# A change to a kernel

A Trainium2 kernel in raw Bass. Each change is traced through the code before it is run; then its result is given, and at the end why.

## The inputs

From the reference program:

~~~python
D_MODEL = 1024
BATCH = 1
SEQ = 1024
DEPTH = 1
CHUNK = 64
HEAD_DIM = 64
SB_HEADS = D_MODEL // 4 // HEAD_DIM
SB_WIDTH = SB_HEADS * HEAD_DIM
SB_BLOCK = 128
LRU_WIDTH = D_MODEL // 2
LRU_BLOCKS = 8
LRU_BLOCK_DIM = LRU_WIDTH // LRU_BLOCKS
LRU_C = 8.0
CONV_WIDTH = 4
SWA_HEADS = D_MODEL // 4 // HEAD_DIM
SWA_KV_HEADS = 2
SWA_GROUP = SWA_HEADS // SWA_KV_HEADS
SWA_WIDTH = SWA_HEADS * HEAD_DIM
SWA_KV_WIDTH = SWA_KV_HEADS * HEAD_DIM
WINDOW = 128
WINDOW_CHUNKS = WINDOW // CHUNK
REL_BUCKETS = 32
REL_MAX_DIST = 128
D_MIX = SB_WIDTH + LRU_WIDTH + SWA_WIDTH
D_IN = 3 * SB_WIDTH + 2 * LRU_WIDTH + SWA_WIDTH + 2 * SWA_KV_WIDTH
D_FF = 4 * D_MODEL
EPS = 1e-6
NEG_INF = -1e30
kernel_name = "hymba_style_sb_rglru_swa_encoder"
_drawn_inputs = setup_inputs
def setup_inputs(seed: int = 0) -> dict:
    key = jax.random.key(seed)
    ks = jax.random.split(key, 20)
    f32 = jnp.float32
    L = DEPTH
    def nrm(k, shape, scale):
        return jax.random.normal(k, shape, f32) * scale
    def gain(k, shape):
        return 1.0 + 0.05 * jax.random.normal(k, shape, f32)
    a0 = jax.random.uniform(ks[10], (L, LRU_WIDTH), f32, 0.9, 0.999)
    return {
        "x": jax.random.normal(ks[0], (BATCH, SEQ, D_MODEL), f32),
        "g_pre_mix": gain(ks[1], (L, D_MODEL)),
        "w_in": nrm(ks[2], (L, D_MODEL, D_IN), D_MODEL ** -0.5),
        "conv_w": nrm(ks[3], (L, CONV_WIDTH, LRU_WIDTH), CONV_WIDTH ** -0.5),
        "conv_b": nrm(ks[4], (L, LRU_WIDTH), 0.01),
        "lru_wa": nrm(ks[5], (L, LRU_BLOCKS, LRU_BLOCK_DIM, LRU_BLOCK_DIM), LRU_BLOCK_DIM ** -0.5),
        "lru_ba": nrm(ks[6], (L, LRU_WIDTH), 0.01),
        "lru_wx": nrm(ks[7], (L, LRU_BLOCKS, LRU_BLOCK_DIM, LRU_BLOCK_DIM), LRU_BLOCK_DIM ** -0.5),
        "lru_bx": nrm(ks[8], (L, LRU_WIDTH), 0.01),
        "lru_lambda": jnp.log(a0) - jnp.log1p(-a0),
        "swa_sinks": nrm(ks[9], (L, SWA_HEADS), 0.5),
        "rel_bias": nrm(ks[11], (REL_BUCKETS, SWA_HEADS), 0.5),
        "g_group": gain(ks[12], (L, D_MIX)),
        "w_out": nrm(ks[13], (L, D_MIX, D_MODEL), D_MIX ** -0.5),
        "g_post_mix": gain(ks[14], (L, D_MODEL)),
        "g_pre_mlp": gain(ks[15], (L, D_MODEL)),
        "w_ff_in": nrm(ks[16], (L, D_MODEL, D_FF), D_MODEL ** -0.5),
        "w_ff_out": nrm(ks[17], (L, D_FF, D_MODEL), D_FF ** -0.5),
        "g_post_mlp": gain(ks[18], (L, D_MODEL)),
    }
def setup_inputs(seed=0):
    import zlib
    import numpy as np
    out = dict(_drawn_inputs(seed))
    spreads = {}
    factors = {'lru_ba': 41.591, 'lru_bx': 29.392, 'swa_sinks': 200.0}
    for name, (base, spread) in spreads.items():
        noise = np.random.default_rng([zlib.crc32(name.encode()), seed]).standard_normal(out[name].shape)
        drawn = base * np.exp(spread * noise) if base else spread * noise
        out[name] = __import__('jax').numpy.asarray(drawn.astype(out[name].dtype))
    for name, factor in factors.items():
        out[name] = (out[name] * factor).astype(out[name].dtype)
    return out
~~~

## The kernel

This version passes the check below. Parts that the changes do not touch are left out, as marked.

~~~python
import math
from contextlib import ExitStack
import numpy as np
import concourse.bass as bass
from concourse import mybir
F32 = mybir.dt.float32
F32R = mybir.dt.float32r
U32 = mybir.dt.uint32
ALU = mybir.AluOpType
ACT = mybir.ActivationFunctionType
AX_X = mybir.AxisListType.X
P = 128
BANK = 512
S = 1024
D = 1024
HEAD = 64
CHUNK = 64
DFF = 4 * D
LRU_TILES = 4
# ... lines 20 to 24 left out
SCALE = 1.0 / math.sqrt(HEAD)
GELU_C = 2.0 * math.sqrt(2.0 / math.pi)
TOK = S // P
KD = D // P
HALVES = S // BANK
GRANULE = 256
IN_COLS = [768, 1024, 1280, 1536, 0, 256, 512, 1792, 2048]
N_IN = len(IN_COLS)
OUT_K = 4
N_OUT = 4
FF_STEP = 512
N_STEPS = DFF // FF_STEP
G0 = N_IN + N_OUT
# ... lines 38 to 47 left out
def encoder_layer(nc, x, g_pre_mix, w_in, conv_w, conv_b, lru_wa, lru_ba, lru_wx, lru_bx,
# ... lines 49 to 52 left out
    with ExitStack() as ctx:
        K = 1024
        base = (nc.sbuf_base + 31) // 32 * 32
        ACT_AT, W_AT, STAGE_AT, Y_AT, X_AT, WORK_AT, CONST_AT = (
# ... lines 57 to 59 left out
        def at(name, shape, offset, dt=F32):
            return nc.alloc_sbuf_tensor_at(name, shape, dt, offset=offset)
# ... lines 62 to 65 left out
        def sem(name):
            return ctx.enter_context(nc.semaphore(name))
        act_hi = at("act_hi", [P, KD, S], ACT_AT, F32R)
        act_lo = at("act_lo", [P, KD, S], ACT_AT + 32 * K, F32R)
        vtok = at("vtok", [P, TOK, 256], ACT_AT)
        cvtok = at("cvtok", [P, TOK, P], ACT_AT + 8 * K)
        cvshift = at("cvshift", [P, TOK, P], ACT_AT + 12 * K)
# ... lines 73 to 82 stand in the diff
        junk_tail = at("junk_tail", [P, D], ACT_AT + 32 * K)
        w_hi = at("w_hi", [P, 2, 2048], W_AT, F32R)
# ... lines 85 to 87 left out
        xr = at("xr", [P, 10, S], X_AT)
        f_hi = at("f_hi", [P, OUT_K, S], X_AT, F32R)
        f_lo = at("f_lo", [P, OUT_K, S], X_AT + 16 * K, F32R)
        relu = at("relu", [P, 2, S], X_AT + 32 * K)
        work = at("work", [P, 6, S], WORK_AT)
        f_sq = at("f_sq", [P, 2, S], WORK_AT)
        ident = const("ident", P)
# ... lines 95 to 97 left out
        g_pre_mix_c = const("g_pre_mix_c", KD)
        g_pre_mlp_c = const("g_pre_mlp_c", KD)
        g_group_c = const("g_group_c", KD)
# ... lines 101 to 116 left out
        rstd = const("rstd", 3 * TOK)
# ... lines 118 to 123 left out
        rel_row = work[0:4, 1, 0:REL_SPAN + 1]
        flip = work[0:CHUNK, 3, 0:P]
# ... lines 126 to 132 stand in the diff
        gate_w_zero, gate_w_loaded = sem("gate_w_zero"), sem("gate_w_loaded")
        rel_summed, rel_copied, rel_stored, rel_back = (
            sem("rel_summed"), sem("rel_copied"), sem("rel_stored"), sem("rel_back"))
        band_ready, band_copied = sem("band_ready"), sem("band_copied")
# ... lines 137 to 143 left out
        proj_ready, proj_copied = sem("proj_ready"), sem("proj_copied")
# ... lines 145 to 149 left out
        v_turned, v_copied, cv_shifted = sem("v_turned"), sem("v_copied"), sem("cv_shifted")
        win_scores, win_max, win_exp, win_probs = (
            sem("win_scores"), sem("win_max"), sem("win_exp"), sem("win_probs"))
        win_turned, win_pt, win_out, win_copied = (
# ... lines 154 to 161 stand in the diff
            sem("mix_hi"), sem("mix_lo"))
        y_ready, y_added = sem("y_ready"), sem("y_added")
        xb_loaded = [sem(f"xb_loaded{i}") for i in range(2)]
# ... lines 165 to 181 left out
        sv_t = [y[:, 4, :], y[:, 5, :]]
        cq_t = [y[:, 6, :], y[:, 7, :]]
        ck_t, cv_t = xr[:, 8, :], xr[:, 9, :]
        o_t = [work[:, 0, :], work[:, 1, :], *[xr[:, 4 + c, :] for c in range(LRU_TILES)],
               work[:, 2, :], work[:, 3, :]]
        def w_slot(t, slot, kind):
            v = t[:, slot, :]
            return (v.rearrange("p (k n) -> p k n", k=KD) if kind == "in"
# ... lines 190 to 195 stand in the diff
            return 4 * g + 3 + n
        def slot_free(eng, g, q=None, m=None):
# ... lines 198 to 208 left out
        SB = [(p, half, j, max(0, P * j - BANK * half))
              for p in range(2) for half in range(HALVES)
              for j in reversed(range(4 * (half + 1)))]
        def first_of_chain(s):
            return s == 0 or SB[s][:2] != SB[s - 1][:2]
        def last_of_chain(s):
            return s == len(SB) - 1 or SB[s][:2] != SB[s + 1][:2]
        def chain_of(s):
            return 2 * SB[s][0] + SB[s][1]
        def diagonal(s):
            return SB[s][2] * P >= SB[s][1] * BANK
        def masked(eng, s, raw, on_diagonal):
            if diagonal(s):
# ... lines 222 to 229 stand in the diff
                if not (isinstance(piece, int) and piece < 2):
                    sp.wait_ge(w_lo_ready, piece - 1)
                sp.dma_start(dst, src).then_inc(stage_loaded[slot], 16)
# ... lines 233 to 237 left out
            def load_out(g, w, rows, col):
                for s in range(2):
                    half_granule(stage[:, s, :].rearrange("p (k n) -> p k n", k=2),
                                 w[bass.ds(rows[s], 2 * P), col:col + BANK]
                                 .rearrange("(k p) n -> p k n", p=P), 2 * g + s, s)
# ... lines 243 to 247 left out
            for g in range(2, N_IN):
                load_in(g, w_in[0], IN_COLS[g])
                if g == 2:
                    sp.wait_ge(rel_copied, 1)
                    sp.dma_start(rel_dram, rel_row).then_inc(rel_stored, 16)
                    sp.wait_ge(rel_stored, 16)
                    sliding = bass.AP(rel_dram.tensor, 0, [[1, CHUNK], [REL_SPAN + 1, 4], [1, P]])
                    sp.dma_start(rel_slide, sliding).then_inc(rel_back, 16)
# ... lines 256 to 262 stand in the diff
            sp.wait_ge(mix_lo, KD)
# ... lines 264 to 270 stand in the diff
            load_in(G0 + 1, w_ff_in[0], GRANULE)
            for i in range(TOK):
                sp.wait_ge(h_ready, i + 1)
                sp.dma_start(h_dram[P * i:P * (i + 1), :], y[:, i, :]).then_inc(h_stored, 16)
# ... lines 275 to 287 left out
            sp.wait_ge(hid_ready, 8 * N_STEPS)
            sp.dma_start(h_back[:, :, :], h_dram.rearrange("(i p) d -> p i d", p=P))\
                .then_inc(h_loaded, 16)
            for i in range(TOK):
# ... lines 292 to 298 stand in the diff
            def after(ins):
                n[0] += 1
                ins.then_inc(pool_step, 1)
                pool.wait_ge(pool_step, n[0])
# ... lines 303 to 315 left out
            for c in range(LRU_TILES):
                g = xr[:, 4 + c, :]
                poly = work[:, 4, :]
                pool.wait_ge(proj_copied, tile_copied(2 + c // 2, c % 2))
                if c:
                    pool.wait_ge(gelu_used, c)
# ... lines 322 to 330 stand in the diff
                return nc.gpsimd.affine_select(out=t, in_=t, compare_op=ALU.is_gt, fill=0.0,
                                               base=0, pattern=[[0, 2], [1, P]],
                                               channel_multiplier=-1)
            def weights_mask(s):
                if diagonal(s):
                    b, c0 = s % 2, SB[s][3]
# ... lines 337 to 357 stand in the diff
                pool.wait_ge(y_scaled, i + 1)
# ... lines 359 to 367 left out
        def _(pe):
# ... lines 369 to 416 left out
            def token_major(slot, a_hi, a_lo, s, ks, bank, first=0, last=OUT_K - 1):
                whi, wlo = w_slot(w_hi, slot, "out"), w_slot(w_lo, slot, "out")
                for k in ks:
                    toks = slice(P * s, P * (s + 1))
                    mm = three_passes(ps[:, bank, :],
                                      (a_hi[:, k, toks], a_lo[:, k, toks]),
                                      (whi[:, k, :], wlo[:, k, :]), k == first, k == last)
                return mm
# ... lines 425 to 455 left out
            def group_sums(grp, bank, squares):
                tiles = GROUPS[grp]
                pe.wait_ge(grp_sq, sum(len(x) for x in GROUPS[:grp + 1]))
                for n in range(len(tiles)):
                    for i in range(TOK):
                        mm = nc.tensor.matmul(ps[:, bank, i:i + 1],
                                              squares[n][:, P * i:P * (i + 1)], ones[:, :],
# ... lines 463 to 487 stand in the diff
                    i, e = divmod(c, 2)
                    lo = max(0, CHUNK * (c - 1))
                    off = P - min(P, CHUNK * (c + 1) - lo)
                    mm = nc.tensor.matmul(
                        ps[CHUNK * e:CHUNK * (e + 1), b + i // 4,
                           P * (i % 4) + off:P * (i % 4 + 1)],
                        qt[rows, CHUNK * c:CHUNK * (c + 1)], ck_t[rows, lo:CHUNK * (c + 1)],
                        start=True, stop=True)
# ... lines 496 to 501 stand in the diff
                    mm = nc.tensor.transpose(ps[:, 4 + i // 4, P * (i % 4):P * (i % 4 + 1)],
                                             swa_p[:, h % 2, i, :], ident[:, :])
                mm.then_inc(win_turned, 1)
            def window_out(h):
# ... lines 506 to 511 left out
                for c in range(2 * TOK):
                    i, e = divmod(c, 2)
                    v = cvtok if e else cvshift
                    mm = nc.tensor.matmul(
                        ps[HEAD * (h % 2):HEAD * (h % 2 + 1), 6 + i // 4,
                           P * (i % 4) + CHUNK * e:P * (i % 4) + CHUNK * (e + 1)],
                        v[:, i, HEAD * kv:HEAD * (kv + 1)],
# ... lines 519 to 528 stand in the diff
                if s < 2:
# ... lines 530 to 532 left out
                for a in range(2):
                    rows = slice(HEAD * a, HEAD * (a + 1))
                    mm = nc.tensor.matmul(ps[:, 2 * (s % 2) + a, c0:],
                                          sk_t[p][rows, P * j:P * (j + 1)],
                                          sq_t[p][rows, BANK * half + c0:BANK * (half + 1)],
# ... lines 538 to 606 stand in the diff
                    if first and a == 0:
# ... lines 608 to 638 left out
        def _(act):
            n_step = [0]
            def after(ins):
                n_step[0] += 1
                ins.then_inc(act_step, 1)
                act.wait_ge(act_step, n_step[0])
            def split_hi(g, slot, q=None, m=None):
                slot_free(act, g, q, m)
                for s in range(2):
                    act.wait_ge(stage_loaded[s], 16 * (g + 1))
                    nc.scalar.copy(w_hi[:, slot, 1024 * s:1024 * (s + 1)], stage[:, s, :])\
                        .then_inc(w_hi_ready, 1)
# ... lines 651 to 672 left out
            def group_rsqrt(grp):
                cols = slice(TOK * grp, TOK * (grp + 1))
                act.wait_ge(grp_var, grp + 1)
                after(nc.scalar.activation(ln_var[:, cols], var[:, cols], ACT.Ln))
                nc.scalar.activation(rs0[:, cols], ln_var[:, cols], ACT.Exp, scale=-0.5)\
                    .then_inc(grp_rs0, 1)
            def round_inputs(first, half, gain):
                for k in range(KD):
                    t = first + KD * half + k
                    act.wait_ge(xt_ready, t + 1)
# ... lines 683 to 693 stand in the diff
                                 (lam_c, lru_lambda)):
                    act.dma_start(dst[:, :], src[0].rearrange("(c p) -> p c", p=P))\
                        .then_inc(consts_loaded, 16)
# ... lines 697 to 702 left out
            for m, w in enumerate((lru_wa, lru_wx)):
                for blk in range(2 * LRU_TILES):
                    r = HEAD * (blk % 2)
# ... lines 706 to 712 stand in the diff
            for i in range(4):
# ... lines 714 to 762 left out
            act.wait_ge(v_turned, 1)
            nc.scalar.preload_act_table_set("natural_log_exp_and_others")
            for b in range(4):
# ... lines 766 to 773 stand in the diff
                nc.scalar.activation(swa_p[:, b], swa_p[:, b], ACT.Exp).then_inc(win_exp, 1)
# ... lines 775 to 782 stand in the diff
                nc.scalar.copy(swa_pt[:, h % 2].rearrange("p i k -> p (i k)"),
                               ps[:, 4:6, :].rearrange("p b n -> p (b n)")).then_inc(win_pt, 1)
                if h % 2:
# ... lines 786 to 798 stand in the diff
                                     ps[:, 2 * (s % 2):2 * (s % 2) + 2, c0:], ACT.Exp)\
                    .then_inc(w_raw, 1)
# ... lines 801 to 808 stand in the diff
                act.wait_ge(z_abs, s + 1)
                after(nc.scalar.activation(e, e, ACT.Exp))
                nc.scalar.activation(e, e, ACT.Ln, bias=1.0).then_inc(sp_ln, 1)
                if s:
# ... lines 813 to 834 stand in the diff
            for j in range(4):
                act.wait_ge(y_added, banks_out(3) + 4 * (j + 1))
# ... lines 837 to 874 left out
        def _(dve):
            n_step = [0]
            def after(ins):
                n_step[0] += 1
                ins.then_inc(dve_step, 1)
                dve.wait_ge(dve_step, n_step[0])
            def split_lo(g, slot):
                for s in range(2):
                    dve.wait_ge(w_hi_ready, 2 * g + s + 1)
                    cols = slice(1024 * s, 1024 * (s + 1))
                    nc.vector.tensor_tensor(w_lo[:, slot, cols], stage[:, s, :],
                                            w_hi[:, slot, cols].bitcast(F32), ALU.subtract)\
                        .then_inc(w_lo_ready, 1)
# ... lines 888 to 899 left out
            def group_variance(grp, bank):
                cols = slice(TOK * grp, TOK * (grp + 1))
                dve.wait_ge(grp_sum, grp + 1)
                nc.vector.tensor_scalar(var[:, cols], ps[:, bank, 0:TOK],
                                        1.0 / (P * len(GROUPS[grp])), EPS, ALU.mult, ALU.add)\
                    .then_inc(grp_var, 1)
            def group_rsqrt(grp):
                dve.wait_ge(grp_rs0, grp + 1)
                after(newton(slice(TOK * grp, TOK * (grp + 1))))
            def rest_inputs(first, half, gain):
                for k in range(KD):
                    t = first + KD * half + k
                    dve.wait_ge(u_hi_ready, t + 1)
                    toks = slice(BANK * half, BANK * (half + 1))
                    nc.vector.scalar_tensor_tensor(
# ... lines 915 to 926 stand in the diff
            after(nc.vector.tensor_scalar(neg_decay_c[:, :], decay_c[:, :], -LRU_C, None, ALU.mult))
            nc.vector.tensor_scalar(decay_c[:, :], decay_c[:, :], LRU_C, None,
                                    ALU.mult).then_inc(lam_done, 1)
# ... lines 930 to 932 left out
            def convolution(c):
# ... lines 934 to 943 left out
                for lag in range(1, CONV_WIDTH):
                    after(ins)
                    ins = nc.vector.scalar_tensor_tensor(
# ... lines 947 to 969 left out
            def copy_scaled(g, half, n):
# ... lines 971 to 980 left out
                for dst, rows in parts:
                    ins = nc.vector.scalar_tensor_tensor(out=dst, in0=src[rows, :], scalar=scale,
# ... lines 983 to 985 left out
            for g in range(N_IN):
# ... lines 987 to 994 left out
                if 2 <= g < 2 + LRU_TILES:
# ... lines 996 to 1008 stand in the diff
                m = m_row[:, TOK * b:TOK * (b + 1)]
# ... lines 1010 to 1028 left out
            def window_norm(h):
# ... lines 1030 to 1033 left out
                after(nc.vector.tensor_reduce(d, s, AX_X, ALU.add))
                after(nc.vector.tensor_tensor(d, d, sink_e[:, TOK * b:TOK * (b + 1)], ALU.add))
# ... lines 1036 to 1081 stand in the diff
                                               in1=row_g, op0=ALU.mult, op1=ALU.mult)\
                    .then_inc(inc, 1)
            def norm_pair(j, ready, inc):
# ... lines 1085 to 1117 stand in the diff
            rest_inputs(2 * KD, 1, g_pre_mlp_c)
            dve.wait_ge(rs_row_ready, 2)
# ... lines 1120 to 1186 left out
~~~

## The check

Each version is built for the chip and then run in the instruction-level simulator with its race detector on. The run must end, and the outputs must be finite and agree with the reference within bounds. A version can fail by a data race, a semaphore race, a deadlock, NaN or inf, wrong values, a read of memory that it has not written, or a refusal by the build. The simulator fills memory that was never written with NaN and refuses most reads of bytes that still belong to an earlier tile.

## Change 1, to the kernel above

~~~diff
--- before.py
+++ after.py
@@ -73,10 +73,13 @@
         sb_e = at("sb_e", [P, 2, 2, BANK], ACT_AT + 16 * K)
         sb_l = at("sb_l", [P, 2, 2, BANK], ACT_AT + 24 * K)
         sb_w = at("sb_w", [P, 2, 2, BANK], ACT_AT + 32 * K)
-        neg_tri = at("neg_tri", [P, P], ACT_AT + 60 * K)
-        neg_ones = at("neg_ones", [P, P], ACT_AT + 61 * K)
+        neg_raw = at("neg_raw", [P, 2, P], ACT_AT + 8 * K)
+        neg_tri = at("neg_tri", [P, P], ACT_AT + 9 * K, F32R)
+        neg_ones = at("neg_ones", [P, P], ACT_AT + 9 * K + 512, F32R)
         x_again = at("x_again", [P, 4, D], ACT_AT + 16 * K)
-        sb_later = at("sb_later", [P, 2, BANK], ACT_AT + 40 * K)
+        sb_hi = at("sb_hi", [P, 2, 2, BANK], ACT_AT + 40 * K, F32R)
+        sb_lo = at("sb_lo", [P, 2, 2, BANK], ACT_AT + 24 * K, F32R)
+        y_early = at("y_early", [P, 4, D], ACT_AT + 48 * K)
         swa_p = at("swa_p", [P, 2, TOK, P], ACT_AT + 44 * K)
         swa_pt = at("swa_pt", [P, 2, TOK, P], ACT_AT + 52 * K)
         h_back = at("h_back", [P, TOK, D], ACT_AT)
@@ -126,7 +129,7 @@
         rel_slide = work[0:CHUNK, 2, 0:4 * P].rearrange("p (h k) -> p h k", h=4)
         ps = ctx.enter_context(nc.psum_tensor("ps", [P, 8, BANK], F32))
         x_loaded = [sem(f"x_loaded{i}") for i in range(2)]
-        consts_loaded = sem("consts_loaded")
+        gain_loaded, consts_loaded = sem("gain_loaded"), sem("consts_loaded")
         stage_loaded = [sem(f"stage_loaded{i}") for i in range(2)]
         w_hi_ready, w_lo_ready = sem("w_hi_ready"), sem("w_lo_ready")
         tables_ready, flip_ready = sem("tables_ready"), sem("flip_ready")
@@ -154,8 +157,11 @@
             sem("win_turned"), sem("win_pt"), sem("win_out"), sem("win_copied"))
         z_ready, z_abs, sp_ln, log_raw, log_masked = (
             sem("z_ready"), sem("z_abs"), sem("sp_ln"), sem("log_raw"), sem("log_masked"))
-        expo_ready, later_ready, w_raw, w_masked, pv_done, o_copied = (
-            sem("expo_ready"), sem("later_ready"), sem("w_raw"), sem("w_masked"),
+        log_hi, log_lo, carry_ready, carry_added, neg_ready = (
+            sem("log_hi"), sem("log_lo"), sem("carry_ready"), sem("carry_added"),
+            sem("neg_ready"))
+        expo_ready, w_raw, w_masked, pv_done, o_copied = (
+            sem("expo_ready"), sem("w_raw"), sem("w_masked"),
             sem("pv_done"), sem("o_copied"))
         grp_sq, grp_sum, grp_var, grp_rs0, mix_hi, mix_lo = (
             sem("grp_sq"), sem("grp_sum"), sem("grp_var"), sem("grp_rs0"),
@@ -190,6 +196,11 @@
                     else v.rearrange("p (k n) -> p k n", k=OUT_K))
         GROUPS = ((2, 3, 4, 5), (6, 7), (0, 1))
         Y0 = 6 * TOK
+        N_EARLY = 9
+        def bank_out(n):
+            return 5 if n < N_EARLY else 4 + n % 4
+        def early(s):
+            return max(0, N_EARLY * (s - 2) // (len(SB) - 2))
         def banks_out(n):
             return TOK * (n if n <= 2 else 2 * n - 2)
         def tile_copied(g, n):
@@ -222,8 +233,11 @@
                 eng.wait_ge(on_diagonal, sum(diagonal(r) for r in range(s + 1)))
             else:
                 eng.wait_ge(raw, s + 1)
-        def summed(s):
+        def carries(s):
             return sum(not last_of_chain(r) for r in range(s + 1))
+        def adds(s):
+            return sum(not first_of_chain(r) for r in range(s + 1))
+        SPLIT_STEP = next((s for s in range(len(SB)) if early(s) >= TOK), len(SB))
         @block.sync
         def _(sp):
             def half_granule(dst, src, piece, slot):
@@ -256,7 +270,8 @@
             for n in range(2):
                 load_out(N_IN + n, w_out[0], (2 * P, 4 * P), 512 * n)
             load_out(N_IN + 2, w_out[0], (6 * P, 0), 0)
-            sp.wait_ge(y_ready, 1)
+            load_out(N_IN + 3, w_out[0], (6 * P, 0), 512)
+            sp.wait_ge(expo_ready, len(SB))
             for i in range(4):
                 sp.dma_start(x_again[:, i, :], x[0, P * i:P * (i + 1), :])\
                     .then_inc(xb_loaded[0], 16)
@@ -264,7 +279,6 @@
             for i in range(4):
                 sp.dma_start(work[:, i, :], x[0, P * (i + 4):P * (i + 5), :])\
                     .then_inc(xb_loaded[1], 16)
-            load_out(N_IN + 3, w_out[0], (6 * P, 0), 512)
             sp.wait_ge(grp_var, 3)
             sp.dma_start(work[:, 4, :], g_post_mix.partition_broadcast(P)).then_inc(rows_loaded, 16)
             load_in(G0, w_ff_in[0], 0)
@@ -292,7 +306,7 @@
                 sp.wait_ge(out_ready, i + 1)
                 sp.dma_start(out[0, P * i:P * (i + 1), :], y[:, i, :]).then_inc(out_stored, 16)
             sp.wait_ge(out_stored, 16 * TOK)
-        N_CONST_LOADS = 11
+        N_CONST_LOADS = 10
         @block.gpsimd
         def _(pool):
             n = [0]
@@ -322,9 +336,9 @@
                 after(nc.gpsimd.tensor_tensor(poly, g, g, ALU.mult))
                 after(nc.gpsimd.tensor_scalar(poly, poly, 0.044715, 1.0, ALU.mult, ALU.add))
                 nc.gpsimd.tensor_tensor(poly, poly, g, ALU.mult).then_inc(gelu_poly, 1)
-            pool.wait_ge(v_turned, 2)
-            after(nc.gpsimd.memset(neg_ones[:, :], -1.0))
-            nc.gpsimd.affine_select(out=neg_tri[:, :], in_=neg_ones[:, :], compare_op=ALU.is_ge,
+            pool.wait_ge(win_out, 4)
+            after(nc.gpsimd.memset(neg_raw[:, 1, :], -1.0))
+            nc.gpsimd.affine_select(out=neg_raw[:, 0, :], in_=neg_raw[:, 1, :], compare_op=ALU.is_ge,
                                     fill=0.0, base=0, pattern=[[-1, P]],
                                     channel_multiplier=1).then_inc(tables_ready, 1)
             def keep_before(t):
@@ -337,21 +351,11 @@
                     pool.wait_ge(w_raw, s + 1)
                     keep_before(sb_w[:, b, :, c0:c0 + P]).then_inc(w_masked, 1)
             for s, (p, half, j, c0) in enumerate(SB):
-                b = s % 2
-                if first_of_chain(s):
-                    if s:
-                        pool.wait_ge(expo_ready, s)
-                    after(nc.gpsimd.memset(sb_later[:, :, :], 0.0))
                 if diagonal(s):
                     pool.wait_ge(log_raw, s + 1)
-                    keep_before(sb_l[:, b, :, c0:c0 + P]).then_inc(log_masked, 1)
+                    keep_before(sb_l[:, s % 2, :, c0:c0 + P]).then_inc(log_masked, 1)
                 if s:
                     weights_mask(s - 1)
-                if not last_of_chain(s):
-                    masked(pool, s, log_raw, log_masked)
-                    pool.wait_ge(expo_ready, s + 1)
-                    nc.gpsimd.tensor_tensor(sb_later[:, :, c0:], sb_later[:, :, c0:],
-                                            sb_l[:, b, :, c0:], ALU.add).then_inc(later_ready, 1)
             weights_mask(len(SB) - 1)
             for i in range(TOK):
                 pool.wait_ge(xb_loaded[i // 4], 64)
@@ -463,25 +467,25 @@
                                               start=n == 0 and i == 0, stop=n == len(tiles) - 1,
                                               skip_group_check=True)
                 mm.then_inc(grp_sum, 1)
-            pe.wait_ge(proj_copied, 4 * N_IN)
-            group_sums(0, 2, [xr[:, c, :] for c in range(4)])
-            for i in range(TOK):
-                for a in range(2):
-                    mm = nc.tensor.transpose(ps[:, 4 + i // 2, 256 * (i % 2) + P * a:
-                                                256 * (i % 2) + P * (a + 1)],
-                                             sv_t[a][:, P * i:P * (i + 1)], ident[:, :])
-            mm.then_inc(v_turned, 1)
-            for i in range(TOK):
-                mm = nc.tensor.transpose(ps[:, i // 4, P * (i % 4):P * (i % 4 + 1)],
-                                         cv_t[:, P * i:P * (i + 1)], ident[:, :])
-            mm.then_inc(v_turned, 1)
+            def turn_v():
+                for i in range(TOK):
+                    for a in range(2):
+                        mm = nc.tensor.transpose(ps[:, 4 + i // 2, 256 * (i % 2) + P * a:
+                                                    256 * (i % 2) + P * (a + 1)],
+                                                 sv_t[a][:, P * i:P * (i + 1)], ident[:, :])
+                mm.then_inc(v_turned, 1)
+                for i in range(TOK):
+                    mm = nc.tensor.transpose(ps[:, 2 + i // 4, P * (i % 4):P * (i % 4 + 1)],
+                                             cv_t[:, P * i:P * (i + 1)], ident[:, :])
+                mm.then_inc(v_turned, 1)
             def window_scores(h):
                 kv, qt = h // 2, cq_t[h % 2]
                 rows = slice(HEAD * kv, HEAD * (kv + 1))
                 b = 2 * (h % 2)
-                pe.wait_ge(v_copied, 6)
+                if h == 0:
+                    pe.wait_ge(proj_copied, 4 * N_IN)
                 if h == 1:
-                    pe.wait_ge(grp_var, 1)
+                    pe.wait_ge(v_copied, 6)
                 if h >= 2:
                     pe.wait_ge(win_max, h - 1)
                 for c in range(2 * TOK):
@@ -496,6 +500,8 @@
                 mm.then_inc(win_scores, 1)
             def window_turn(h):
                 pe.wait_ge(win_probs, h + 1)
+                if h == 0:
+                    pe.wait_ge(grp_var, 1)
                 if h >= 1:
                     pe.wait_ge(win_pt, h)
                 for i in range(TOK):
@@ -519,10 +525,13 @@
                         swa_pt[:, h % 2, i, CHUNK * e:CHUNK * (e + 1)], start=True, stop=True)
                 mm.then_inc(win_out, 1)
             window_scores(0)
+            turn_v()
+            window_scores(1)
+            group_sums(0, 4, [xr[:, c, :] for c in range(4)])
             for h in range(4):
-                if h < 3:
-                    window_scores(h + 1)
                 window_turn(h)
+                if h < 2:
+                    window_scores(h + 2)
                 window_out(h)
             def scores(s):
                 p, half, j, c0 = SB[s]
@@ -538,69 +547,90 @@
                                           start=True, stop=False, skip_group_check=True)
                 mm.then_inc(z_ready, 1)
             def exponents(s):
-                p, half, j, c0 = SB[s]
-                masked(pe, s, log_raw, log_masked)
-                if not first_of_chain(s):
-                    pe.wait_ge(later_ready, summed(s - 1))
+                c0 = SB[s][3]
+                pe.wait_ge(log_lo, s + 1)
                 for a in range(2):
-                    bank = ps[:, 2 * (s % 2) + a, :]
-                    first = first_of_chain(s)
-                    mm = nc.tensor.matmul(bank[:, c0:], neg_tri[:, :], sb_l[:, s % 2, a, c0:],
-                                          start=False, stop=first, skip_group_check=True)
-                    if not first:
-                        c1 = SB[s - 1][3]
-                        mm = nc.tensor.matmul(bank[:, c1:], neg_ones[:, :], sb_later[:, a, c1:],
-                                              start=False, stop=True, skip_group_check=True)
+                    for part in (sb_hi, sb_lo):
+                        mm = nc.tensor.matmul(ps[:, 2 * (s % 2) + a, c0:], neg_tri[:, :],
+                                              part[:, s % 2, a, c0:], start=False,
+                                              stop=part is sb_lo, skip_group_check=True)
                 mm.then_inc(expo_ready, 1)
+            def carry(s):
+                c0 = SB[s][3]
+                if adds(s):
+                    pe.wait_ge(carry_added, adds(s))
+                elif s == 0:
+                    pe.wait_ge(win_copied, 2)
+                for a in range(2):
+                    for part in (sb_hi, sb_lo):
+                        mm = nc.tensor.matmul(ps[:, 6 + a, c0:], neg_ones[:, :],
+                                              part[:, s % 2, a, c0:],
+                                              start=first_of_chain(s) and part is sb_hi,
+                                              stop=part is sb_lo, skip_group_check=True)
+                mm.then_inc(carry_ready, 1)
             def weighted(s):
                 p, half, j, c0 = SB[s]
                 masked(pe, s, w_raw, w_masked)
                 if first_of_chain(s):
-                    if chain_of(s) >= 2:
-                        pe.wait_ge(o_copied, chain_of(s) - 1)
+                    if chain_of(s):
+                        pe.wait_ge(o_copied, chain_of(s))
                     else:
                         pe.wait_ge(win_pt, 4)
                 for a in range(2):
                     mm = nc.tensor.matmul(
-                        ps[HEAD * a:HEAD * (a + 1), 4 + chain_of(s) % 2, c0:],
+                        ps[HEAD * a:HEAD * (a + 1), 4, c0:],
                         vtok[:, j, P * p + HEAD * a:P * p + HEAD * (a + 1)],
                         sb_w[:, s % 2, a, c0:], start=first_of_chain(s),
                         stop=last_of_chain(s), skip_group_check=True)
                 mm.then_inc(pv_done, 1)
+            def recurrent_out(n):
+                g, s = divmod(n, TOK)
+                if s == 0:
+                    pe.wait_ge(w_lo_ready, 2 * (N_IN + g + 1))
+                if n == 0:
+                    pe.wait_ge(mix_lo, 4)
+                    pe.wait_ge(grp_var, 2)
+                elif n < N_EARLY:
+                    pe.wait_ge(y_added, n)
+                elif n < N_EARLY + 4:
+                    if n == N_EARLY:
+                        pe.wait_ge(y_added, N_EARLY)
+                        pe.wait_ge(carry_added, adds(len(SB) - 1))
+                    if bank_out(n) == 4:
+                        pe.wait_ge(o_copied, 4)
+                else:
+                    pe.wait_ge(y_added, n - 3)
+                token_major((N_IN + g) % 2, f_hi, f_lo, s, range(OUT_K), bank_out(n))\
+                    .then_inc(y_ready, 1)
             scores(0)
-            pe.wait_ge(tables_ready, 2)
+            pe.wait_ge(neg_ready, 2)
             for s in range(len(SB)):
                 if s + 1 < len(SB):
                     scores(s + 1)
+                if s and not last_of_chain(s - 1):
+                    carry(s - 1)
                 exponents(s)
                 if s:
                     weighted(s - 1)
                 if s == 1:
-                    pe.wait_ge(win_copied, 2)
-                    group_sums(1, 6, [work[:, 4, :], work[:, 5, :]])
+                    group_sums(1, 5, [work[:, 4, :], work[:, 5, :]])
+                for n in range(early(s), early(s + 1)):
+                    recurrent_out(n)
             weighted(len(SB) - 1)
-            for g in range(N_OUT):
+            for n in range(N_EARLY, 2 * TOK):
+                recurrent_out(n)
+            group_sums(2, 0, [work[:, 4, :], work[:, 5, :]])
+            for g in range(2, N_OUT):
                 slot = (N_IN + g) % 2
                 pe.wait_ge(w_lo_ready, 2 * (N_IN + g + 1))
-                pe.wait_ge(mix_lo, 4 * (g // 2 + 1))
+                pe.wait_ge(mix_lo, KD)
                 for s in range(TOK):
-                    n = banks_out(g) + (s if g < 2 else 2 * s)
-                    if n == 0:
-                        pe.wait_ge(grp_var, 2)
-                        pe.wait_ge(o_copied, 4)
-                    elif n >= 4:
-                        pe.wait_ge(y_added, n - 3)
-                    if g < 2:
-                        token_major(slot, f_hi, f_lo, s, range(OUT_K), 4 + n % 4)\
+                    n = banks_out(g) + 2 * s
+                    for part in range(2):
+                        pe.wait_ge(y_added, n + part - 3)
+                        token_major(slot, act_hi, act_lo, s, (2 * part, 2 * part + 1),
+                                    bank_out(n + part), first=2 * part, last=2 * part + 1)\
                             .then_inc(y_ready, 1)
-                        continue
-                    token_major(slot, act_hi, act_lo, s, (0, 1), 4 + n % 4, last=1)\
-                        .then_inc(y_ready, 1)
-                    pe.wait_ge(y_added, n - 2)
-                    token_major(slot, act_hi, act_lo, s, (2, 3), 4 + (n + 1) % 4, first=2)\
-                        .then_inc(y_ready, 1)
-                if g == 0:
-                    group_sums(2, 0, [work[:, 4, :], work[:, 5, :]])
             def mlp_step(q, first):
                 for a in range(2):
                     g = G0 + 4 * q + a
@@ -683,11 +713,13 @@
                     nc.scalar.activation(act_hi[:, k, BANK * half:BANK * (half + 1)],
                                          ps[:, 4 + t % 4, :], ACT.Copy, scale=gain[:, k:k + 1])\
                         .then_inc(u_hi_ready, 1)
+            with nc.allow_non_contiguous_dma(reason="one element a partition"):
+                act.dma_start(g_pre_mix_c[:, :], g_pre_mix[0].rearrange("(k p) -> p k", p=P))\
+                    .then_inc(gain_loaded, 16)
             act.dma_start(onehot_c, onehot).then_inc(consts_loaded, 16)
             act.dma_start(rel_c[0:REL_BUCKETS, :], rel_bias).then_inc(consts_loaded, 16)
             with nc.allow_non_contiguous_dma(reason="small vectors of one element a partition"):
-                for dst, src in ((g_pre_mix_c, g_pre_mix), (g_pre_mlp_c, g_pre_mlp),
-                                 (g_group_c, g_group)):
+                for dst, src in ((g_pre_mlp_c, g_pre_mlp), (g_group_c, g_group)):
                     act.dma_start(dst[:, :], src[0].rearrange("(k p) -> p k", p=P))\
                         .then_inc(consts_loaded, 16)
                 for dst, src in ((conv_b_c, conv_b), (ba_c, lru_ba), (bx_c, lru_bx),
@@ -706,7 +738,7 @@
                     act.dma_start(gate_w[r:r + HEAD, m, blk // 2, r:r + HEAD], w[0, blk])\
                         .then_inc(gate_w_loaded, 16)
             nc.scalar.preload_act_table_set("natural_log_exp_and_others")
-            act.wait_ge(consts_loaded, 16 * N_CONST_LOADS)
+            act.wait_ge(gain_loaded, 16)
             round_inputs(0, 0, g_pre_mix_c)
             split_hi(0, 0)
             act.wait_ge(eps_ready, 1)
@@ -766,8 +798,7 @@
                 nc.scalar.copy(vtok[:, 2 * b:2 * b + 2, :], ps[:, 4 + b, :]).then_inc(v_copied, 1)
             act.wait_ge(v_turned, 2)
             for b in range(2):
-                nc.scalar.copy(cvtok[:, 4 * b:4 * b + 4, :], ps[:, b, :]).then_inc(v_copied, 1)
-            group_rsqrt(0)
+                nc.scalar.copy(cvtok[:, 4 * b:4 * b + 4, :], ps[:, 2 + b, :]).then_inc(v_copied, 1)
             def window_exp(h):
                 b = h % 2
                 act.wait_ge(win_max, h + 1)
@@ -775,8 +806,10 @@
                 nc.scalar.activation(sink_e[:, TOK * b:TOK * (b + 1)],
                                      m_row[:, TOK * b:TOK * (b + 1)], ACT.Exp, scale=-1.0,
                                      bias=sink_c[:, h:h + 1]).then_inc(win_exp, 1)
+            window_exp(0)
+            window_exp(1)
+            group_rsqrt(0)
             for h in range(4):
-                window_exp(h)
                 act.wait_ge(win_turned, h + 1)
                 if h >= 2:
                     act.wait_ge(win_out, h - 1)
@@ -786,13 +819,20 @@
                     act.wait_ge(win_out, h + 1)
                     nc.scalar.copy(o_t[6 + h // 2], ps[:, 6:8, :].rearrange("p b n -> p (b n)"))\
                         .then_inc(win_copied, 1)
+                if h < 2:
+                    window_exp(h + 2)
+                nc.scalar.activation(f_hi[:, h, :], o_t[2 + h], ACT.Copy,
+                                     scale=g_group_c[:, 2 + h:3 + h]).then_inc(mix_hi, 1)
             act.wait_ge(win_copied, 2)
             for n in range(2):
                 nc.scalar.activation(work[:, 4 + n, :], o_t[6 + n], ACT.Square)\
                     .then_inc(grp_sq, 1)
             def weights_exp(s):
                 c0 = SB[s][3]
-                act.wait_ge(expo_ready, s + 1)
+                if first_of_chain(s):
+                    act.wait_ge(expo_ready, s + 1)
+                else:
+                    act.wait_ge(carry_added, adds(s))
                 if s >= 2:
                     act.wait_ge(pv_done, s - 1)
                 nc.scalar.activation(sb_w[:, s % 2, :, c0:],
@@ -801,8 +841,16 @@
             def output_copy(s):
                 p, half = SB[s][:2]
                 act.wait_ge(pv_done, s + 1)
-                nc.scalar.copy(o_t[p][:, BANK * half:BANK * (half + 1)],
-                               ps[:, 4 + chain_of(s) % 2, :]).then_inc(o_copied, 1)
+                nc.scalar.copy(o_t[p][:, BANK * half:BANK * (half + 1)], ps[:, 4, :])\
+                    .then_inc(o_copied, 1)
+            def round_log(s):
+                c0 = SB[s][3]
+                masked(act, s, log_raw, log_masked)
+                nc.scalar.copy(sb_hi[:, s % 2, :, c0:], sb_l[:, s % 2, :, c0:])\
+                    .then_inc(log_hi, 1)
+            act.wait_ge(tables_ready, 2)
+            for t, dst in enumerate((neg_tri, neg_ones)):
+                nc.scalar.copy(dst[:, :], neg_raw[:, t, :]).then_inc(neg_ready, 1)
             for s in range(len(SB)):
                 c0 = SB[s][3]
                 e = sb_e[:, s % 2, :, c0:]
@@ -813,22 +861,21 @@
                     weights_exp(s - 1)
                 if s >= 2 and last_of_chain(s - 2):
                     output_copy(s - 2)
+                round_log(s)
                 if s == 4:
                     group_rsqrt(1)
-                if s % 2 and s // 2 in range(1, 1 + LRU_TILES):
-                    k = s // 2 - 1
-                    nc.scalar.activation(f_hi[:, k, :], o_t[2 + k], ACT.Copy,
-                                         scale=g_group_c[:, 2 + k:3 + k]).then_inc(mix_hi, 1)
+                if s == SPLIT_STEP:
+                    split_hi(N_IN + 2, N_IN % 2)
             weights_exp(len(SB) - 1)
             output_copy(len(SB) - 1)
-            act.wait_ge(grp_var, 2)
             act.wait_ge(o_copied, 4)
-            for n in range(2):
-                nc.scalar.activation(work[:, 4 + n, :], o_t[n], ACT.Square).then_inc(grp_sq, 1)
             for n, k in enumerate((6, 7, 0, 1)):
                 nc.scalar.activation(act_hi[:, n, :], o_t[k], ACT.Copy,
                                      scale=g_group_c[:, k:k + 1]).then_inc(mix_hi, 1)
-            split_hi(N_IN + 2, N_IN % 2)
+            for n in range(2):
+                nc.scalar.activation(work[:, 4 + n, :], o_t[n], ACT.Square).then_inc(grp_sq, 1)
+            if SPLIT_STEP == len(SB):
+                split_hi(N_IN + 2, N_IN % 2)
             group_rsqrt(2)
             split_hi(N_IN + 3, (N_IN + 1) % 2)
             split_hi(G0, G0 % 2)
@@ -915,12 +962,13 @@
                         out=act_lo[:, k, toks], in0=ps[:, 4 + t % 4, :], scalar=gain[:, k:k + 1],
                         in1=act_hi[:, k, toks].bitcast(F32), op0=ALU.mult, op1=ALU.subtract)\
                         .then_inc(u_lo_ready, 1)
+            dve.wait_ge(gain_loaded, 16)
+            rest_inputs(0, 0, g_pre_mix_c)
+            split_lo(0, 0)
             dve.wait_ge(consts_loaded, 16 * N_CONST_LOADS)
             nc.vector.tensor_scalar(lam_t[:, :].bitcast(U32), lam_c[:, :].bitcast(U32), SIGN, None,
                                     ALU.bitwise_or).then_inc(lam_abs, 1)
             after(nc.vector.tensor_scalar(decay_c[:, :], lam_c[:, :], -1.0, 0.0, ALU.mult, ALU.max))
-            rest_inputs(0, 0, g_pre_mix_c)
-            split_lo(0, 0)
             rsqrt(slice(0, TOK), 1)
             dve.wait_ge(lam_ln, 1)
             after(nc.vector.tensor_tensor(decay_c[:, :], decay_c[:, :], lam_t[:, :], ALU.add))
@@ -996,13 +1044,13 @@
                     convolution(g - 2)
                 copy_scaled(g, 1, 1)
                 split_lo(g + 2, g % 2)
-            group_variance(0, 2)
-            dve.wait_ge(v_copied, 6)
-            nc.vector.memset(cvshift[0:CHUNK, 0, :], 0.0).then_inc(cv_shifted, 1)
-            nc.vector.tensor_copy(cvshift[0:CHUNK, 1:TOK, :], cvtok[CHUNK:P, 0:TOK - 1, :])\
-                .then_inc(cv_shifted, 1)
-            nc.vector.tensor_copy(cvshift[CHUNK:P, :, :], cvtok[0:CHUNK, :, :])\
-                .then_inc(cv_shifted, 1)
+            def shift_v():
+                dve.wait_ge(v_copied, 6)
+                nc.vector.memset(cvshift[0:CHUNK, 0, :], 0.0).then_inc(cv_shifted, 1)
+                nc.vector.tensor_copy(cvshift[0:CHUNK, 1:TOK, :], cvtok[CHUNK:P, 0:TOK - 1, :])\
+                    .then_inc(cv_shifted, 1)
+                nc.vector.tensor_copy(cvshift[CHUNK:P, :, :], cvtok[0:CHUNK, :, :])\
+                    .then_inc(cv_shifted, 1)
             def window_max(h):
                 b = h % 2
                 s = swa_p[:, b]
@@ -1036,46 +1084,77 @@
                 after(nc.vector.reciprocal(d, d))
                 nc.vector.tensor_tensor(s, s, d.unsqueeze(2).to_broadcast([P, TOK, P]),
                                         ALU.mult).then_inc(win_probs, 1)
+            def rest_group(n, k, hi, lo, at_k):
+                dve.wait_ge(mix_hi, n + 1)
+                nc.vector.scalar_tensor_tensor(
+                    out=lo[:, at_k, :], in0=o_t[k], scalar=g_group_c[:, k:k + 1],
+                    in1=hi[:, at_k, :].bitcast(F32), op0=ALU.mult, op1=ALU.subtract)\
+                    .then_inc(mix_lo, 1)
+            window_max(0)
+            shift_v()
+            window_max(1)
+            group_variance(0, 4)
             for h in range(4):
-                window_max(h)
                 window_norm(h)
+                if h == 0:
+                    group_rsqrt(0)
+                if h < 2:
+                    window_max(h + 2)
+                rest_group(h, h + 2, f_hi, f_lo, h)
             def minus_abs(s):
                 c0 = SB[s][3]
                 dve.wait_ge(z_ready, s + 1)
                 nc.vector.tensor_scalar(sb_e[:, s % 2, :, c0:].bitcast(U32),
                                         ps[:, 2 * (s % 2):2 * (s % 2) + 2, c0:].bitcast(U32),
                                         SIGN, None, ALU.bitwise_or).then_inc(z_abs, 1)
-            def rest_group(n, k, hi, lo, at_k):
-                dve.wait_ge(mix_hi, n + 1)
-                nc.vector.scalar_tensor_tensor(
-                    out=lo[:, at_k, :], in0=o_t[k], scalar=g_group_c[:, k:k + 1],
-                    in1=hi[:, at_k, :].bitcast(F32), op0=ALU.mult, op1=ALU.subtract)\
-                    .then_inc(mix_lo, 1)
+            def recurrent_row(n):
+                g, s = divmod(n, TOK)
+                dve.wait_ge(y_ready, n + 1)
+                dst = (y_early if s < 4 else y)[:, s, BANK * g:BANK * (g + 1)]
+                nc.vector.tensor_scalar(dst, ps[:, bank_out(n), :], rstd[:, s:s + 1], None,
+                                        ALU.mult).then_inc(y_added, 1)
             minus_abs(0)
             for s in range(len(SB)):
                 c0 = SB[s][3]
                 dve.wait_ge(sp_ln, s + 1)
                 if s >= 2:
-                    dve.wait_ge(later_ready, summed(s - 2))
+                    dve.wait_ge(carry_ready, carries(s - 2))
                     dve.wait_ge(expo_ready, s - 1)
                 nc.vector.scalar_tensor_tensor(
                     out=sb_l[:, s % 2, :, c0:], in0=ps[:, 2 * (s % 2):2 * (s % 2) + 2, c0:],
                     scalar=0.0, in1=sb_e[:, s % 2, :, c0:], op0=ALU.max, op1=ALU.add)\
                     .then_inc(log_raw, 1)
                 if s + 1 < len(SB):
-                    if s >= 1:
-                        dve.wait_ge(log_raw, s)
+                    dve.wait_ge(log_raw, s + 1)
                     minus_abs(s + 1)
+                dve.wait_ge(log_hi, s + 1)
+                nc.vector.tensor_tensor(sb_lo[:, s % 2, :, c0:], sb_l[:, s % 2, :, c0:],
+                                        sb_hi[:, s % 2, :, c0:].bitcast(F32), ALU.subtract)\
+                    .then_inc(log_lo, 1)
+                if s:
+                    for n in range(early(s - 1), early(s)):
+                        recurrent_row(n)
+                if not first_of_chain(s):
+                    c1 = SB[s - 1][3]
+                    dve.wait_ge(expo_ready, s + 1)
+                    dve.wait_ge(carry_ready, carries(s - 1))
+                    z = ps[:, 2 * (s % 2):2 * (s % 2) + 2, c1:]
+                    nc.vector.tensor_tensor(z, z, ps[:, 6:8, c1:], ALU.add)\
+                        .then_inc(carry_added, 1)
                 if s == 1:
-                    group_rsqrt(0)
-                if s == 3:
-                    group_variance(1, 6)
+                    group_variance(1, 5)
                 if s == 5:
                     group_rsqrt(1)
-                if s % 2 and s // 2 in range(1, 1 + LRU_TILES):
-                    rest_group(s // 2 - 1, s // 2 + 1, f_hi, f_lo, s // 2 - 1)
-            for n, k in enumerate((6, 7, 0, 1)):
-                rest_group(4 + n, k, act_hi, act_lo, n)
+                if s == SPLIT_STEP:
+                    split_lo(N_IN + 2, N_IN % 2)
+            for i, n in enumerate(range(early(len(SB) - 1), 2 * TOK)):
+                recurrent_row(n)
+                if i < 4:
+                    rest_group(4 + i, (6, 7, 0, 1)[i], act_hi, act_lo, i)
+            if SPLIT_STEP == len(SB):
+                split_lo(N_IN + 2, N_IN % 2)
+            group_variance(2, 0)
+            group_rsqrt(2)
             def scaled_row(i, row_g, inc):
                 row = y[:, i, :]
                 nc.vector.scalar_tensor_tensor(out=row, in0=row, scalar=rstd[:, i:i + 1],
@@ -1085,33 +1164,27 @@
                 rsqrt(slice(2 * j, 2 * j + 2), ready)
                 for i in (2 * j, 2 * j + 1):
                     scaled_row(i, work[:, 4, :], inc)
-            for g in range(N_OUT):
+            for g in range(2, N_OUT):
                 cols = slice(BANK * (g % 2), BANK * (g % 2 + 1))
                 for s in range(TOK):
-                    for grp in ((0,) if g < 2 else (1, 2)):
-                        n = banks_out(g) + (s if g < 2 else 2 * s + grp - 1)
+                    for grp in (1, 2):
+                        n = banks_out(g) + 2 * s + grp - 1
                         dve.wait_ge(y_ready, n + 1)
-                        r = rstd[:, TOK * grp + s:TOK * grp + s + 1]
-                        if grp == 0:
-                            nc.vector.tensor_scalar(y[:, s, cols], ps[:, 4 + n % 4, :], r, None,
-                                                    ALU.mult).then_inc(y_added, 1)
-                        else:
-                            if grp == 2:
-                                dve.wait_ge(y_added, n)
-                            nc.vector.scalar_tensor_tensor(
-                                out=y[:, s, cols], in0=ps[:, 4 + n % 4, :], scalar=r,
-                                in1=y[:, s, cols], op0=ALU.mult, op1=ALU.add)\
-                                .then_inc(y_added, 1)
+                        if grp == 2 or s >= 4:
+                            dve.wait_ge(y_added, n)
+                        nc.vector.scalar_tensor_tensor(
+                            out=y[:, s, cols], in0=ps[:, bank_out(n), :],
+                            scalar=rstd[:, TOK * grp + s:TOK * grp + s + 1],
+                            in1=(y_early if grp == 1 and s < 4 else y)[:, s, cols],
+                            op0=ALU.mult, op1=ALU.add).then_inc(y_added, 1)
                     if g == 3 and s % 2 and s > 1:
                         if s == 3:
                             dve.wait_ge(rows_loaded, 16)
                         norm_pair(s // 2 - 1, s // 2 + 1, y_scaled)
                 if g < N_OUT - 1:
-                    split_lo(N_IN + g + 2, (N_IN + g) % 2)
-                if g == 0:
-                    group_variance(2, 0)
-                if g == 1:
-                    group_rsqrt(2)
+                    split_lo(N_IN + g + 1, (N_IN + g + 1) % 2)
+                else:
+                    split_lo(G0, G0 % 2)
             norm_pair(3, 5, y_scaled)
             rest_inputs(2 * KD, 0, g_pre_mlp_c)
             rsqrt(slice(0, TOK), 6)
~~~

### Trace

1. The diff, hunk by hunk.
   - Buffers: neg_raw at 8K, neg_tri and neg_ones at 9K and 9.5K; sb_hi at 40–48K; sb_lo at 24–32K, on top of sb_l; y_early at 48–64K. sb_later goes.
   - Semaphores: gain_loaded, log_hi, log_lo, carry_ready, carry_added, neg_ready; later_ready goes.
   - Helpers: bank_out, early, carries, adds, SPLIT_STEP.
   - SP: load_out(N_IN + 3) moves forward, and x_again waits for `expo_ready, len(SB)`. N_CONST_LOADS becomes 10.
   - Pool: neg_raw is built after win_out 4, and the running sum is dropped.
   - PE: window order, carry in banks 6 and 7, pv in bank 4, early output matmuls in bank 5.
   - ACT: window order, round_log, and squares of o_t[0], o_t[1] after the mix copies.
   - DVE: window order, sb_lo, the carry add, recurrent_row, and rest_group 4..7 inside the row loop.

2. Constants. g_pre_mix leaves the consts_loaded group, so 11 becomes 10. ACT waits for gain_loaded 16 before round_inputs, and DVE does the same. DVE waits for the other constants before reading lam_c. This closes.

3. Small tables. Does neg_raw overwrite live cvtok? Pool waits for `win_out, 4`, the last reader on PE. ACT waits for `tables_ready, 2` before writing neg_tri, and PE waits for `neg_ready, 2`. All bytes are written before they are read.

4. Window phase. window_scores(0) uses banks 0, 1. turn_v uses 4–7, then 2, 3. window_scores(1) takes 2, 3 after v_copied 6. group_sums(0) takes bank 4 after the same wait, and window_turn(0) waits for grp_var 1. DVE runs max 0, shift, max 1, variance, norm 0, max 2. ACT runs exp 0, exp 1, rsqrt, copy 0, exp 2. exp(2) needs max(2), which stands before rest_group(0), so there is no cycle. At h=1, exp(3) needs max(3) and scores(3), which PE issues after turn(1). The loop proceeds. The lines of window_max after its opening lines are left out.

5. f_hi. f_hi[:, h] overlaps xr[:, h], which group_sums(0) reads. That sum precedes window_turn(0) on PE, and ACT waits for win_turned 1 before its write. f_lo[:, h] is exactly o_t[2+h]: it is written in place by the DVE instruction that reads it, after mix_hi h+1. Closed.

6. SB steps. The chains are s=0–3, 4–11, 12–15, 16–23. sb_l of slot s%2 is rewritten after expo_ready s-1 and carry_ready carries(s-2). round_log waits for raw or masked, and sb_lo waits for log_hi. PE waits for log_lo s+1. At s=5, carry(4) waits for adds(4)=3, so the DVE reads of banks 6, 7 from the previous chain are over before start clears them. Later carries cover smaller c0; the new columns have clear bits and are overwritten, as intended.

7. The carry add: `nc.vector.tensor_tensor(z, z, ps[:, 6:8, c1:], ALU.add)`. Is each operand legal? Both z and the second input lie in PSUM. The Trainium skill, under PSUM, says a VectorE instruction may take at most one tensor input from PSUM, and that a second one is read as zeros without an error. On silicon every carry is lost, from s=1 on. Whether the builder refuses this or the simulator models the zeros is not shown by the code. The fault is real by the hardware rule, but its form in this check is open.

8. Ordering of that add. It waits for expo_ready s+1 and carry_ready carries(s-1), and weights_exp(s) waits for carry_added adds(s). ACT at step s needs adds(s-1), given at DVE step s-1, so no cycle arises.

9. Bank 4 for pv. weighted(4) waits for o_copied 1. output_copy(3) stands at ACT step 5, before round_log(5), and needs pv_done 4 from PE step 4. Closed.

10. Early outputs. early(4)=0 and early(5)=1, so recurrent_out(0) runs at PE step 4. It waits for mix_lo 4 and grp_var 2. group_sums(1) writes bank 5 at s=1, and its variance is at DVE step 1. Each later n waits for y_added n. early(22)=8 gives SPLIT_STEP 22; recurrent_out(7) runs at PE step 21, before the weights slot is reused. slot_free is left out. Rows n%8 >= 4 go to y[:, 4..7], whose sv and cq uses have ended; rows 0..3 go to y_early, whose swa_p and swa_pt contents are dead after win_out 4.

11. x_again covers sb_e and sb_l/sb_lo. SP waits for expo_ready 24. exponents(23) follows every carry and waited for the last log_lo, so all readers are finished. Closed.

12. The second reload of x: `sp.wait_ge(mix_lo, KD)`, then a DMA into `work[:, i, :]` for i=0..3. `o_t = [work[:, 0, :], work[:, 1, :], ...]`, and o_t[6], o_t[7] are work[2], work[3]. Which readers of these rows does mix_lo 8 cover? It covers the DVE reads in rest_group(4..7), and through `dve.wait_ge(mix_hi, n + 1)` it covers ACT up to mix_hi 8.

13. ACT order after the change: four `act_hi[:, n, :]` copies raising mix_hi to 8, and only then `nc.scalar.activation(work[:, 4 + n, :], o_t[n], ACT.Square).then_inc(grp_sq, 1)` for n=0, 1. Before the change the squares stood ahead of the copies, so mix_hi 8 implied them. Now they read work[0] and work[1] after the last increment that SP's wait follows from.

14. Does another wait on SP order them? load_out(N_IN + 3) waits on w_lo_ready up to granule 11, split at step 22, ahead of the squares. expo_ready 24 is also ahead. `sp.wait_ge(grp_var, 3)`, which would cover them through grp_sq 8, stands after the work[0..3] DMAs. rest_group(7) follows recurrent_row(11); recurrent_out(8..11) waits for y_added and carry_added, and none waits for grp_sq. group_sums(2), the only consumer of grp_sq 8, comes after recurrent_out(15). No path orders the squares before the DMA writes of work[0], work[1].

15. Other reuse. The squares write work[4], work[5] after group_sums(1) finished, by pv_done of the last step. group_sums(2) writes bank 0 after recurrent_out(9) waited for carry_added; the last weights_exp readers precede o_copied 4, waited for at n=12. In the last output loops n=16 waits for y_added 13, which frees bank 4. These close.

16. Weighing. The read of o_t[0], o_t[1] against the SP DMA is unordered on every schedule, although the square will usually run earlier in time; a race detector reports the missing order. The two-PSUM-input add is a second fault: it would be met earlier if the builder refuses it, or would give wrong values if zeros are modelled. The printed lines fix only the first outcome, so a data race is forecast, with a build refusal as the main alternative.

Verdict before the run: it fails with a data race (chance of passing: 8 in 100).

### Result

The version was refused by the build.

~~~text
AssertionError: tensor_tensor: in0 and in1 cannot both be in PSUM; an instruction reads at most one non-scalar input from PSUM (copy one to SBUF first)
  line 1257, in kernel: encoder_layer(nc, *args, out)
  line 921, in encoder_layer: @block.vector
  line 1142, in _: nc.vector.tensor_tensor(z, z, ps[:, 6:8, c1:], ALU.add)\
~~~

## Trying a fix

Step 7 found this: the message's `in0` and `in1` are `z` and `ps[:, 6:8, c1:]`. The carry needs an SBUF copy; dead `cvshift` offers 4 KiB. No other printed DVE line pairs PSUM inputs. Steps 13 and 14's race needs SP waiting on `grp_sq`.

~~~diff
--- before.py
+++ after.py
@@ -81,4 +81,5 @@
         sb_lo = at("sb_lo", [P, 2, 2, BANK], ACT_AT + 24 * K, F32R)
         y_early = at("y_early", [P, 4, D], ACT_AT + 48 * K)
+        sb_carry = at("sb_carry", [P, 2, BANK], ACT_AT + 12 * K)
         swa_p = at("swa_p", [P, 2, TOK, P], ACT_AT + 44 * K)
         swa_pt = at("swa_pt", [P, 2, TOK, P], ACT_AT + 52 * K)
@@ -277,4 +278,5 @@
                     .then_inc(xb_loaded[0], 16)
             sp.wait_ge(mix_lo, KD)
+            sp.wait_ge(grp_sq, sum(len(tiles) for tiles in GROUPS))
             for i in range(4):
                 sp.dma_start(work[:, i, :], x[0, P * (i + 4):P * (i + 5), :])\
@@ -1140,5 +1142,6 @@
                     dve.wait_ge(carry_ready, carries(s - 1))
                     z = ps[:, 2 * (s % 2):2 * (s % 2) + 2, c1:]
-                    nc.vector.tensor_tensor(z, z, ps[:, 6:8, c1:], ALU.add)\
+                    after(nc.vector.tensor_copy(sb_carry[:, :, c1:], ps[:, 6:8, c1:]))
+                    nc.vector.tensor_tensor(z, z, sb_carry[:, :, c1:], ALU.add)\
                         .then_inc(carry_added, 1)
                 if s == 1:
~~~

One PSUM input remains, and `after` orders copy before add. `carry_ready` follows PE's wait for the previous `carry_added`, so `sb_carry` is free for reuse; `act_hi[:, 3, :]` overwrites it only after the last add. `grp_sq` reaches 4 + 2 + 2 = 8 after both late squares, which need nothing from SP, so no cycle arises. The left-out waits and the untested rest of the reordering are the main risk; a pass is moderately likely. Chance of passing: 66 in 100.

The patched version passed the check.

The pass confirms that the refusal is gone; the patched version was not run on a chip. It cures the operand fault: the add takes its second input from `sb_carry`. The price is a copy and a wait in DVE's order, and SP's reload now waits for the late squares. No run tested the `grp_sq` hunk alone, so that race is unproven; moving the squares back ahead of the `act_hi` copies would also order them. The statement that the late squares need nothing from SP is too broad: on ACT they follow `split_hi(N_IN + 2, N_IN % 2)` at step 22, which waits for SP's `load_out(N_IN + 2, ...)`. SP issues that load before its new wait, so there is still no cycle.

## Why change 1 failed

The deciding rule is the one in the message and on the Trainium skill's PSUM page: one non-scalar PSUM input per VectorE instruction. The builder applies it while creating the instruction, so no schedule matters. Before the change Pool kept the running sum in SBUF, in `sb_later`, and PE's matmuls added it to the scores inside PSUM, so no VectorE instruction had to join two PSUM operands.

The trace in hindsight. Step 7 had the right line and the right rule, then left open whether the builder refuses it. Step 16 ranked the missing order above it and forecast a data race. Yet a refusal by the build is among the check's ways to fail, and the build comes before any simulated access, so a refusal is met before any race. Both slices of `ps` were in the printed lines.

The second fault, in steps 12 to 14, was not reached by the run of the failing version, which ended at the build. By the code it stands: the squares of `o_t[0]` and `o_t[1]` follow the last `mix_hi` increment, and none of SP's printed waits before the DMA into `work[:, i, :]` is ordered after those squares.

To carry over. For a VectorE instruction with two tensor inputs, check the memory of both: at most one may lie in PSUM; a pointer scalar does not count, nor do the inputs of the `MATCH_VALUE_LOAD` + `FIND_INDEX_8` and `MATCH_VALUE_LOAD` + `MATCH_REPLACE_8` pairs. Here the build refused a `tensor_tensor` with two, ahead of any race elsewhere in the change. Moving an accumulation from matmuls into a VectorE add is one way to meet the rule.
